# A change to a kernel

A Trainium2 kernel in Tile. Each change is traced through the code before it is run; then its result is given, and at the end why.

## The inputs

From the reference program:

~~~python
D_MODEL = 2048
BATCH = 1
SEQ = 128
DEPTH = 2
DEC_BATCH = 1
DEC_SEQ = 256
PAST_LEN = 128
GRID_W = 64
HEAD_DIM = 128
ROPE_QUARTER = HEAD_DIM // 4
ROPE_THETA = 10000.0
NORM_EPS = 1e-6
Q_BLOCK = 128
A_HEADS = 8
A_DK = 128
A_DV = 128
A_CHUNK = 32
A_W = A_HEADS * A_DV
B_HEADS = 8
B_KV_HEADS = 2
B_GROUP = B_HEADS // B_KV_HEADS
B_W = B_HEADS * HEAD_DIM
C_HEADS = 16
C_KV_HEADS = 4
C_GROUP = C_HEADS // C_KV_HEADS
C_W = C_HEADS * HEAD_DIM
WINDOW = 128
L0_SIZES = (A_HEADS * A_DK, A_HEADS * A_DK, A_HEADS * A_DK, A_W, A_W,
            B_W, B_KV_HEADS * HEAD_DIM, B_KV_HEADS * HEAD_DIM, B_W)
L0_IN = 3 * A_HEADS * A_DK + 2 * A_W + 2 * B_W + 2 * B_KV_HEADS * HEAD_DIM
L1_SIZES = (C_W, C_KV_HEADS * HEAD_DIM, C_KV_HEADS * HEAD_DIM, C_W)
L1_IN = 2 * C_W + 2 * C_KV_HEADS * HEAD_DIM
kernel_name = "hybrid_hgrn2_axialgqa_swa_prefix_dit_step"
_drawn_inputs = setup_inputs
def setup_inputs(seed: int = 0) -> dict:
    key = jax.random.key(seed)
    ks = jax.random.split(key, 32)
    D = D_MODEL
    def nrm(k, shape, s):
        return jax.random.normal(k, shape, jnp.float32) * s
    return {
        "x_prompt": nrm(ks[0], (BATCH, SEQ, D), 1.0),
        "x_sample": nrm(ks[1], (DEC_BATCH, DEC_SEQ, D), 1.0),
        "state_l0_hgrn": nrm(ks[2], (DEC_BATCH, 2, A_HEADS, A_DK, A_DV), 0.5),
        "cache_l0_k": nrm(ks[3], (DEC_BATCH, PAST_LEN, B_KV_HEADS, HEAD_DIM), 1.0),
        "cache_l0_v": nrm(ks[4], (DEC_BATCH, PAST_LEN, B_KV_HEADS, HEAD_DIM), 1.0),
        "cache_l1_k": nrm(ks[5], (DEC_BATCH, PAST_LEN, C_KV_HEADS, HEAD_DIM), 1.0),
        "cache_l1_v": nrm(ks[6], (DEC_BATCH, PAST_LEN, C_KV_HEADS, HEAD_DIM), 1.0),
        "c": nrm(ks[7], (DEC_BATCH, D), 1.0),
        "c_ctx": nrm(ks[8], (D,), 1.0),
        "lb_gamma": nrm(ks[9], (DEPTH + 1, 2, A_HEADS * A_DK), 0.1),
        "l0_norm": 1.0 + nrm(ks[10], (D,), 0.1),
        "l0_w_mod": nrm(ks[11], (D, 3 * D), D ** -0.5),
        "l0_b_mod": nrm(ks[12], (3 * D,), 0.02),
        "l0_w_in": nrm(ks[13], (D, L0_IN), D ** -0.5),
        "l0_w_out": nrm(ks[14], (A_W + B_W, D), (A_W + B_W) ** -0.5),
        "l0_a_onorm": 1.0 + nrm(ks[15], (A_DV,), 0.1),
        "l0_b_qnorm": 1.0 + nrm(ks[16], (HEAD_DIM,), 0.1),
        "l0_b_knorm": 1.0 + nrm(ks[17], (HEAD_DIM,), 0.1),
        "l1_norm": 1.0 + nrm(ks[18], (D,), 0.1),
        "l1_w_mod": nrm(ks[19], (D, 3 * D), D ** -0.5),
        "l1_b_mod": nrm(ks[20], (3 * D,), 0.02),
        "l1_w_in": nrm(ks[21], (D, L1_IN), D ** -0.5),
        "l1_w_out": nrm(ks[22], (C_W, D), C_W ** -0.5),
        "l1_c_qnorm": 1.0 + nrm(ks[23], (HEAD_DIM,), 0.1),
        "l1_c_knorm": 1.0 + nrm(ks[24], (HEAD_DIM,), 0.1),
        "l1_c_sink": nrm(ks[25], (C_HEADS,), 0.5),
    }
def setup_inputs(seed=0):
    import zlib
    import numpy as np
    out = dict(_drawn_inputs(seed))
    spreads = {}
    factors = {'state_l0_hgrn': 22.838,
     'cache_l0_k': 3.755,
     'cache_l0_v': 3.163,
     'l0_b_qnorm': 8.0,
     'l1_c_qnorm': 8.0,
     'l1_c_sink': 8.0}
    for name, (base, spread) in spreads.items():
        noise = np.random.default_rng([zlib.crc32(name.encode()), seed]).standard_normal(out[name].shape)
        drawn = base * np.exp(spread * noise) if base else spread * noise
        out[name] = jnp.asarray(drawn.astype(out[name].dtype))
    for name, factor in factors.items():
        out[name] = (out[name] * factor).astype(out[name].dtype)
    return out
~~~

## The kernel

This version passes the check below. Parts that the changes do not touch are left out, as marked.

~~~python
from contextlib import ExitStack
import concourse.bass as bass
import concourse.tile as tile
from concourse import mybir
from concourse._compat import with_exitstack
F32 = mybir.dt.float32
F32R = mybir.dt.float32r
U8 = mybir.dt.uint8
AF = mybir.ActivationFunctionType
ALU = mybir.AluOpType
AX = mybir.AxisListType
P = 128
D = 2048
KT = D // P
T = 384
EPS = 1e-6
NEG = -1e30
BOOST = 100000
RATE = 1.2
RATE0 = 0.6
RAWB = 4
HIB = 3
LOB = 2
T2B = 2
LAG = 2
PB = 2
SRAW = 3
RATE1 = 0.9
WEIGHT = 0.2
RATE2 = 0.6
RATE3 = 0.6
MRAWB = 2
START = ((0, 1), (1, 3), (3, 6), (6, 10), (10, 16))
C_ID, C_ONE, C_SCAN, C_SEL, C_ALL = 0, 128, 256, 640, 646
C_COS, C_SIN, C_ALL2 = 0, 256, 512
@with_exitstack
def trunk_kernel(ctx: ExitStack, tc: tile.TileContext, I, O):
    nc = tc.nc
    PSUM = bass.MemoryType.PSUM
    cpool = ctx.enter_context(tc.tile_pool(name="cpool", bufs=1))
    wpool = ctx.enter_context(tc.tile_pool(name="wpool", bufs=1))
    hpool = ctx.enter_context(tc.tile_pool(name="hpool", bufs=1))
    tpool = ctx.enter_context(tc.tile_pool(name="tpool", bufs=1))
    mpool = ctx.enter_context(tc.tile_pool(name="mpool", bufs=1))
    st_ctx = ctx.enter_context(ExitStack())
    spool = st_ctx.enter_context(tc.tile_pool(name="spool", bufs=1))
    psm = ctx.enter_context(tc.tile_pool(name="psm", bufs=4, space=PSUM))
    psx = ctx.enter_context(tc.tile_pool(name="psx", bufs=4, space=PSUM))
    uid = [0]
    def nm(s):
        uid[0] += 1
        return f"{s}_{uid[0]}"
    def px():
        return psx.tile([P, 512], F32, tag="px", name=nm("px"))
    def t6(tag, dt=F32):
        return tpool.tile([P, 1536], dt, tag=f"t{tag}", name=nm(f"t{tag}"))
    def small(n, tag="sm", bufs=3):
        return mpool.tile([P, n], F32, tag=f"{tag}{n}", name=nm(tag), bufs=bufs)
    queue, due, pace = [], [], [0.0, 0.0]
    def later(n, f):
        while len(due) <= n:
            due.append([])
        due[n].append(f)
    def step():
        if due:
            for f in due.pop(0):
                f()
        while queue:
            try:
                pace[0] -= WEIGHT * (next(queue[0]) or 0)
                return
            except StopIteration:
                queue.pop(0)
    def drain():
        while queue or due:
            step()
    ct = cpool.tile([P, C_ALL], F32, name="ct")
    nc.sync.dma_start(ct, I["consts"])
    ident = ct[:, C_ID:C_ID + P]
    ones = ct[:, C_ONE:C_ONE + P]
    one1 = ct[:, C_ONE:C_ONE + 1]
    scanm = ct[:, C_SCAN:C_SCAN + T]
    sel, sel4 = ct[:, C_SEL:C_SEL + 2], ct[:, C_SEL + 2:C_SEL + 6]
    nhalf = cpool.tile([P, 48], F32, name="nhalf")
    nc.vector.memset(nhalf, -0.5)
    def load_x(tag, g, eng):
        t = t6(tag).rearrange("p (b c) -> p b c", b=3)
        cs = slice(g * 512, (g + 1) * 512)
        eng.dma_start(t[:, 0, :], I["x_prompt"][0, :, cs])
        eng.dma_start(t[:, 1:3, :], I["x_sample"][0, :, cs].rearrange("(b p) c -> p b c", p=P))
        return t
    xs = [load_x("ABCD"[g], g, nc.sync) for g in range(4)]
    rowc = spool.tile([P, P], F32, name="rowc")
    rowa = spool.tile([P, P], F32, name="rowa")
    nc.scalar.dma_start(rowc[0:16, :], I["c_ctx"].rearrange("(k p) -> k p", p=P))
    nc.scalar.dma_start(rowc[16:32, :], I["c"][0].rearrange("(k p) -> k p", p=P))
    for l in range(2):
        nc.scalar.dma_start(rowa[64 * l:64 * l + 16, :], I[f"l{l}_norm"].rearrange("(k p) -> k p", p=P))
        nc.scalar.dma_start(rowa[64 * l + 16:64 * l + 64, :], I[f"l{l}_b_mod"].rearrange("(k p) -> k p", p=P))
    par = cpool.tile([P, 256], F32, name="par")
    def turn_rows(rows, n, c0):
        pt = px()
        nc.tensor.transpose(pt[:, 0:n], rows[0:n, :], ident[0:n, 0:n])
        nc.vector.tensor_copy(par[:, c0:c0 + n], pt[:, 0:n])
    gcol = [par[:, 128 + 64 * l:128 + 64 * l + 16] for l in range(2)]
    bcol = [par[:, 128 + 64 * l + 16:128 + 64 * l + 64] for l in range(2)]
    turn_rows(rowc, 32, 0)
    cs32 = spool.tile([P, KT * 32], F32, name="cs32").rearrange("p (k c) -> p k c", k=KT)
    nc.vector.memset(cs32, 0.0)
    th = small(32)
    nc.scalar.activation(th, par[:, 0:32], AF.Tanh, scale=0.5)
    nc.vector.scalar_tensor_tensor(out=th, in0=th, scalar=1.0, in1=par[:, 0:32], op0=ALU.add, op1=ALU.mult)
    csil = cpool.tile([P, KT, 2], F32, name="csil")
    thv = th.rearrange("p (c k) -> p k c", c=2)
    nc.vector.tensor_scalar(out=csil, in0=thv, scalar1=0.5, scalar2=None, op0=ALU.mult)
    nc.vector.tensor_copy(cs32[:, :, 0:2], csil)
    mk = cpool.tile([P, 4 * P], U8, name="mk")
    m_ge, m_le, m_gt, m_lt = (mk[:, i * P:(i + 1) * P] for i in range(4))
    lb = cpool.tile([P, 16], F32, name="lb")
    onh = cpool.tile([P, 1], F32, name="onh")
    nsink = cpool.tile([P, 16], F32, name="nsink")
    sink = cpool.tile([P, 16], F32, name="sink")
    def load_params():
        mkf = mpool.tile([P, 512], F32, tag="t2", bufs=T2B, name="mkf")
        nc.gpsimd.dma_start(mkf, I["masks"])
        nc.vector.tensor_copy(mk, mkf)
        rowb = spool.tile([P, P], F32, name="rowb")
# ... lines 128 to 133 left out
        lbe = spool.tile([P, 3, 16], F32, name="lbe")
# ... lines 135 to 146 left out
    def swap(out, a, b):
        for i in range(2):
            nc.vector.tensor_tensor(out=out[..., i, :], in0=a[..., 1 - i, :], in1=b[..., i, :], op=ALU.mult)
    def quart(ap):
        return ap.rearrange("p (a two q) -> p a two q", two=2, q=32)
    def rope_tables(w, cosb, sinb):
        wb = apool.tile([P, P], F32, tag=f"wb_{w[-5:]}", name=nm("wb"))
        nc.gpsimd.dma_start(wb, I[w].partition_broadcast(P))
        cw = apool.tile([P, 2, P], F32, tag=f"cw_{w[-5:]}", name=nm("cw"))
        sw = apool.tile([P, 2, P], F32, tag=f"sw_{w[-5:]}", name=nm("sw"))
        for b in range(2):
            nc.vector.tensor_tensor(out=cw[:, b], in0=cosb[:, b], in1=wb, op=ALU.mult)
            swap(quart(sw[:, b]), quart(wb), quart(sinb[:, b]))
        return wb, cw, sw
    modc = [cpool.tile([P, 48, 2], F32, name=f"modc{l}") for l in range(2)]
    acol = [cpool.tile([P, KT, 2], F32, name=f"acol{l}") for l in range(2)]
    def w_view(w, k0, nk, c0, n=512):
        return w[k0 * P:(k0 + nk) * P, c0:c0 + n].rearrange("(k p) c -> p k c", p=P)
    def mod_cols(l, k0, nk, cp):
        like = (lambda a: a.rearrange("p (h b) c -> p h b c", h=2)) if len(cp.shape) == 4 else (lambda a: a)
        nc.vector.tensor_tensor(
            out=like(modc[l][:, k0:k0 + nk, :]), in0=cp,
            in1=like(bcol[l][:, k0:k0 + nk].unsqueeze(2).broadcast_to([P, nk, 2])), op=ALU.add)
        if KT <= k0 < 2 * KT:
            q = slice(k0 - KT, k0 - KT + nk)
            nc.vector.scalar_tensor_tensor(
                out=acol[l][:, q, :], in0=modc[l][:, k0:k0 + nk, :], scalar=1.0,
                in1=gcol[l][:, q].unsqueeze(2).broadcast_to([P, nk, 2]), op0=ALU.add, op1=ALU.mult)
    csil_g = [csil, csil]
    def mod_acc(l, c0):
        acc = mpool.tile([P, 2, 1024], F32, tag="acc", name=nm("acc"))
        cs = csil_g[l] if c0 >= 2 * D else csil
        for kt in range(KT):
            raw = wpool.tile([P, 1024], F32, tag="mraw", bufs=MRAWB, name=nm("mraw"))
            nc.sync.dma_start(raw, I[f"l{l}_w_mod"][kt * P:kt * P + P, c0:c0 + 1024])
            for c in range(2):
                s = cs[:, kt, c:c + 1]
                if kt == 0:
                    nc.vector.tensor_scalar(out=acc[:, c], in0=raw, scalar1=s, scalar2=None, op0=ALU.mult)
                else:
                    nc.vector.scalar_tensor_tensor(out=acc[:, c], in0=raw, scalar=s, in1=acc[:, c],
                                                   op0=ALU.mult, op1=ALU.add)
            yield
        return acc
    def mod_part(l, k0):
        acc = yield from mod_acc(l, k0 * P)
        ps = px()
        for j in range(4):
            nc.tensor.matmul(ps[32 * j:32 * j + 32, :], lhsT=ones[:, 0:32],
                             rhs=acc[:, j % 2, 512 * (j // 2):512 * (j // 2) + 512], start=True, stop=True)
        ev = mpool.tile([P, 512], F32, tag="t2", bufs=T2B, name=nm("ev"))
        nc.scalar.copy(ev, ps)
        yield
        cp = px()
        for b in range(4):
            nc.tensor.matmul(cp[:, 4 * b:4 * b + 4], lhsT=ev[:, b * P:b * P + P], rhs=sel4, start=True, stop=True)
        mod_cols(l, k0, 8, cp[:, 0:16].rearrange("p (b h c) -> p h b c", b=4, h=2))
        yield
    gates = {}
    def mod_gates(l, g0, tags, ready):
        acc = yield from mod_acc(l, 2 * D + 512 * g0)
        while not ready[0]:
            yield
        for i in range(2):
            bb = mpool.tile([P, 512], F32, tag="t2", bufs=T2B, name=nm("bb"))
            c0 = 2 * D + 512 * (g0 + i)
            nc.gpsimd.dma_start(bb, I[f"l{l}_b_mod"][c0:c0 + 512].partition_broadcast(P))
            gb = t6(tags[i])[:, 0:1024].rearrange("p (c n) -> p c n", c=2)
            for c in range(2):
                ps = px()
                nc.tensor.matmul(ps, lhsT=ones, rhs=acc[:, c, 512 * i:512 * i + 512], start=True, stop=True)
                nc.vector.tensor_tensor(out=gb[:, c], in0=ps, in1=bb, op=ALU.add)
            gates[l, g0 + i] = gb
        yield
    mods, rows, now = [], [], []
    def unit():
        while now or rows or mods:
            if not now:
                now.append((rows or mods).pop(0))
            try:
                next(now[0])
                return
            except StopIteration:
                now.pop()
    def pump():
        pace[0] += pace[1]
        while pace[0] >= 1.0:
            unit()
            pace[0] -= 1.0
    def finish(key):
        while key not in gates:
            unit()
    def finish_mods():
        while mods or now:
            unit()
    def w_piece(pool, tag, bufs, w, kt, nk, c0, n):
        raw = pool.tile([P, nk, n], F32, tag=tag, bufs=bufs, name=nm("raw"))
        nc.sync.dma_start(raw, w_view(w, kt, nk, c0, n))
        hi = wpool.tile([P, nk, n], F32R, tag="whi", bufs=HIB, name=nm("whi"))
        nc.scalar.copy(hi, raw)
        lo = wpool.tile([P, nk, n], F32R, tag="wlo", bufs=LOB, name=nm("wlo"))
        nc.vector.tensor_tensor(out=lo, in0=raw, in1=hi.bitcast(F32), op=ALU.subtract)
        return hi, lo
    def group(w, c0, hq, fm, after=None, n=512):
        nt = 4 if fm else 3
        nk = 1024 // n
        ps = [psm.tile([P, 512], F32, tag="mm", name=nm("mm"))[:, 0:T if fm else n] for _ in range(nt)]
        for kt in range(0, KT, nk):
            hh, hl = hq[kt // 4]
            with tc.high_priority(BOOST):
                hi, lo = w_piece(wpool, "raw", RAWB, w, kt, nk, c0, n)
            for c in range(nt):
                cs = slice(c * P, c * P + P)
                for k in range(nk):
                    kq = kt % 4 + k
                    if fm:
                        ops = ((hi[:, k, cs], hh[:, kq]), (hi[:, k, cs], hl[:, kq]), (lo[:, k, cs], hh[:, kq]))
                    else:
                        ops = ((hh[:, kq, cs], hi[:, k]), (hh[:, kq, cs], lo[:, k]), (hl[:, kq, cs], hi[:, k]))
                    for i, (a, b) in enumerate(ops):
# ... lines 267 to 272 left out
        return ps
    def group_a(w, c0, hq, after=None):
        return group(w, c0, hq, True, after)
    def group_b(w, c0, hq, n=512):
        return group(w, c0, hq, False, n=n)
    def hq_tiles(q):
        return [hpool.tile([P, 4, T], F32R, tag=f"h{s}{q}", name=nm(f"h{s}{q}")) for s in ("h", "l")]
    def sum_sq(ss, x, g):
        for b in range(3):
            junk = mpool.tile([P, 512], F32, tag="t2", bufs=T2B, name=nm("junk"))
            nc.scalar.activation(junk[:, 0:x.shape[2]], x[:, b, :], AF.Square, accum_out=ss[:, b, g:g + 1])
    def turn_x(x, xt, copy):
        for k in range(xt.shape[1]):
            ps = px()
            for b in range(3):
                nc.tensor.transpose(ps[:, b * P:b * P + P], x[:, b, k * P:k * P + P], ident)
            copy(xt[:, k, :], ps[:, 0:T])
    def rpow(out, ss, n, eps):
        nc.vector.tensor_scalar(out=out, in0=ss, scalar1=1.0 / n, scalar2=eps, op0=ALU.mult, op1=ALU.add)
        nc.gpsimd.tensor_tensor(out=out, in0=out, in1=nhalf[:, 0:out.shape[1]], op=ALU.pow)
    def rstd_row(ss, rb=None):
        r = mpool.tile([P, 32], F32, tag="r", name=nm("r"))[:, 0:3]
        nc.vector.tensor_reduce(out=r, in_=ss, axis=AX.X, op=ALU.add)
        rpow(r, r, D, EPS)
        dg = mpool.tile([P, 3, P], F32, tag="t2", bufs=T2B, name=nm("dg"))
        for b in range(3):
            nc.vector.tensor_scalar(out=dg[:, b], in0=ident, scalar1=r[:, b:b + 1], scalar2=None, op0=ALU.mult)
        ps = px()
# ... lines 301 to 305 left out
    CT = ((0, slice(0, P)), (1, slice(P, T)))
    def modulate(l, q, xt, rb, hq=None, parts=((0, 4),)):
        hh, hl = hq_tiles(q) if hq is None else hq
        for k0, k1 in parts:
# ... lines 310 to 319 left out
    def modulate_quick(l, q, xt, rb):
        hh, hl = hq_tiles(q)
        for k in range(4):
            kt = 4 * q + k
            for c, s in CT:
                a, b = acol[l][:, kt, c:c + 1], modc[l][:, kt, c:c + 1]
                nc.vector.scalar_tensor_tensor(out=xt[:, k, s], in0=xt[:, k, s], scalar=a, in1=rb[:, s],
                                               op0=ALU.mult, op1=ALU.mult)
                nc.scalar.activation(hh[:, k, s], xt[:, k, s], AF.Identity, bias=b)
                nc.vector.scalar_tensor_tensor(out=hl[:, k, s], in0=xt[:, k, s], scalar=b,
                                               in1=hh[:, k, s].bitcast(F32), op0=ALU.add, op1=ALU.subtract)
        return hh, hl
    def split(dst, k, src, scale=None):
        hi, lo = dst[0][:, k], dst[1][:, k]
        if scale is None:
            nc.scalar.copy(hi, src)
            nc.vector.tensor_tensor(out=lo, in0=src, in1=hi.bitcast(F32), op=ALU.subtract)
        else:
            nc.scalar.activation(hi, src, AF.Copy, scale=scale)
            nc.vector.scalar_tensor_tensor(out=lo, in0=src, scalar=scale, in1=hi.bitcast(F32), op0=ALU.mult,
                                           op1=ALU.subtract)
    RS = 1.0 / P
    def k_prep(l, kv, kh, vv, tabs, pool, ck, cv):
        wb, cw, sw = tabs
        n = kh * P
        ss = small(3 * kh)
        for b in range(3):
            for h in range(kh):
                junk = mpool.tile([P, 512], F32, tag="t2", bufs=T2B, name=nm("junk"))
                nc.scalar.activation(junk[:, 0:P], kv[:, b, h * P:h * P + P], AF.Square,
                                     accum_out=ss[:, b * kh + h:b * kh + h + 1])
        rpow(ss, ss, P, EPS)
        kc = pool.tile([P, 768], F32, tag="p", bufs=PB, name=nm("ck"))
        nc.gpsimd.dma_start(kc[:, 0:n], ck[0].rearrange("s h d -> s (h d)"))
        for b in range(3):
            k3 = kv[:, b, 0:n].rearrange("p (h d) -> p h d", d=P)
            rb = ss[:, b * kh:(b + 1) * kh].unsqueeze(2).broadcast_to([P, kh, P])
            if b == 0:
                nc.vector.tensor_tensor(out=k3, in0=k3, in1=rb, op=ALU.mult)
                nc.vector.tensor_tensor(out=k3, in0=k3, in1=wb.unsqueeze(1).broadcast_to([P, kh, P]), op=ALU.mult)
            else:
                rope(kv[:, b, 0:n], kh, cw[:, b - 1], sw[:, b - 1])
                nc.vector.tensor_tensor(out=k3, in0=k3, in1=rb, op=ALU.mult)
            yield 0.8 * kh
        nc.gpsimd.dma_start(O[f"k{l}"][0].rearrange("s h d -> s (h d)"), kv[:, 0, 0:n])
        nc.gpsimd.dma_start(O[f"v{l}"][0].rearrange("s h d -> s (h d)"), vv[:, 0, :])
        kT = pool.tile([P, 4, 512], F32, tag="kT", name=nm("kT"))
        for h in range(kh):
            ps = px()
            for i, src in enumerate((kv[:, 1, :], kv[:, 2, :], kc, kv[:, 0, :])):
                nc.tensor.transpose(ps[:, i * P:i * P + P], src[:, h * P:h * P + P], ident)
            nc.scalar.copy(kT[:, h], ps)
        vc = pool.tile([P, 512], F32, tag="cv", name=nm("cv"))
        nc.gpsimd.dma_start(vc[:, 0:n], cv[0].rearrange("s h d -> s (h d)"))
        vs = [vv[:, 1, :], vv[:, 2, :], vc, vv[:, 0, :]]
        return kT, vs
    def rope(x, nh, cw, sw):
        x3 = x.rearrange("p (h d) -> p h d", d=P)
        t2 = mpool.tile([P, 512], F32, tag="t2", bufs=T2B, name=nm("t2"))
        xv = x.rearrange("p (h a two q) -> p h a two q", h=nh, two=2, q=32)
        tv = t2[:, 0:nh * P].rearrange("p (h a two q) -> p h a two q", h=nh, two=2, q=32)
        sv = sw.rearrange("p (a two q) -> p a two q", two=2, q=32).unsqueeze(1).broadcast_to([P, nh, 2, 2, 32])
        for i in range(2):
            nc.vector.tensor_tensor(out=tv[:, :, :, i, :], in0=xv[:, :, :, 1 - i, :], in1=sv[:, :, :, i, :], op=ALU.mult)
        nc.vector.tensor_tensor(out=x3, in0=x3, in1=cw.unsqueeze(1).broadcast_to([P, nh, P]), op=ALU.mult)
        nc.vector.tensor_tensor(out=x, in0=x, in1=t2[:, 0:nh * P], op=ALU.add)
    def q_prep(qr, tabs, tag):
        wb, cw, sw = tabs
        rs = small(12, "rs", 4)
        for b in range(3):
            for h in range(4):
                junk = mpool.tile([P, 512], F32, tag="t2", bufs=T2B, name=nm("junk"))
                nc.scalar.activation(junk[:, 0:P], qr[:, b, h * P:h * P + P], AF.Square,
                                     accum_out=rs[:, 4 * b + h:4 * b + h + 1])
        rpow(rs, rs, 1.0, P * EPS)
        nrs = small(12, "nrs", 4)
        nc.vector.tensor_scalar(out=nrs, in0=rs, scalar1=-1.0, scalar2=None, op0=ALU.mult)
        q3 = qr[:, 0, :].rearrange("p (h d) -> p h d", d=P)
        nc.vector.tensor_tensor(out=q3, in0=q3, in1=wb.unsqueeze(1).broadcast_to([P, 4, P]), op=ALU.mult)
        for b in (1, 2):
            rope(qr[:, b, :], 4, cw[:, b - 1], sw[:, b - 1])
            yield 2.6
        qT = t6(tag).rearrange("p (b c) -> p b c", b=3)
        for b in range(3):
            ps = px()
            for h in range(4):
                nc.tensor.transpose(ps[:, h * P:h * P + P], qr[:, b, h * P:h * P + P], ident)
            nc.scalar.copy(qT[:, b], ps)
        return qT, rs, nrs
    def attend(l, g, units, qT, rs, nrs, kT, vs, oT, pool, pttags):
        def scores(b, hs, ptt):
            n = P if b == 0 else T
            nh = len(hs)
            i = 4 * b + hs[0]
            p = pool.tile([P, 768], F32, tag="p", bufs=PB, name=nm("p"))[:, 0:nh * n].rearrange("p (h k) -> p h k", h=nh)
            mx, nb, sm = (small(nh, t, 4) for t in ("mx", "nb", "sum"))
            ss = []
            if b == 0:
                s = px()
                for j, h in enumerate(hs):
                    nc.tensor.matmul(s[:, j * P:j * P + P], lhsT=qT[:, b, h * P:h * P + P],
                                     rhs=kT[:, g, 3 * P:4 * P], start=True, stop=True)
                    ss.append(s[:, j * P:j * P + P])
                nc.vector.tensor_reduce(out=mx, in_=s.rearrange("p (h k) -> p h k", h=4), axis=AX.X, op=ALU.max)
            else:
                for j, h in enumerate(hs):
                    s = px()
                    nc.tensor.matmul(s[:, 0:n], lhsT=qT[:, b, h * P:h * P + P], rhs=kT[:, g, 0:n], start=True, stop=True)
                    if l == 1:
                        nc.vector.copy_predicated(s[:, P:2 * P] if b == 1 else s[:, 0:P], m_gt if b == 1 else m_lt, neg)
                    nc.vector.tensor_reduce(out=mx[:, j:j + 1], in_=s[:, 0:n], axis=AX.X, op=ALU.max)
                    ss.append(s[:, 0:n])
            nc.vector.tensor_tensor(out=nb, in0=mx, in1=nrs[:, i:i + nh], op=ALU.mult)
            if l == 1:
                sk = slice(4 * g + hs[0], 4 * g + hs[0] + nh)
                nc.vector.tensor_tensor(out=nb, in0=nb, in1=nsink[:, sk], op=ALU.min)
            for j in range(nh):
                nc.scalar.activation(p[:, j], ss[j], AF.Exp, bias=nb[:, j:j + 1], scale=rs[:, i + j:i + j + 1],
                                     accum_out=sm[:, j:j + 1])
            if l == 1:
                nc.vector.tensor_tensor(out=nb, in0=nb, in1=sink[:, sk], op=ALU.add)
                nc.scalar.activation(nb, nb, AF.Exp)
                nc.vector.tensor_tensor(out=sm, in0=sm, in1=nb, op=ALU.add)
            nc.vector.tensor_scalar(out=sm, in0=sm, scalar1=2.0, scalar2=None, op0=ALU.mult)
            nc.vector.reciprocal(sm, sm)
            for j in range(nh):
                nc.scalar.activation(p[:, j], p[:, j], AF.Copy, scale=sm[:, j:j + 1])
            later(LAG, lambda: turn(b, hs, p, ptt))
            if hs[-1] == 3:
                later(LAG + 1, lambda: values(b, ptt))
        def turn(b, hs, p, ptt):
            if b == 0:
                pp = px()
                for j in range(4):
                    nc.tensor.transpose(pp[:, j * P:j * P + P], p[:, j], ident)
                nc.scalar.copy(ptt[:, 0], pp)
                return
            for j, h in enumerate(hs):
                pp = px()
                for k in range(3):
                    nc.tensor.transpose(pp[:, k * P:k * P + P], p[:, j, k * P:k * P + P], ident)
                nc.scalar.copy(ptt[:, :, h * P:h * P + P], pp[:, 0:T].rearrange("p (k c) -> p k c", c=P))
        def values(b, ptt):
            ks = (3,) if b == 0 else (0, 1, 2)
            o = px()
            for j, kb in enumerate(ks):
                nc.tensor.matmul(o, lhsT=vs[kb][:, g * P:g * P + P], rhs=ptt[:, j], start=(j == 0), stop=(j == len(ks) - 1))
            nc.scalar.copy(oT[:, :, b * P:b * P + P], o.rearrange("p (h t) -> p h t", h=4))
        for b in units:
            ptt = t6(pttags[b % 2]).rearrange("p (k c) -> p k c", k=3)
            for hs in ((0, 1, 2, 3),) if b == 0 else ((0, 1), (2, 3)):
                scores(b, hs, ptt)
                yield 1.5
    def gate_fm(ps, out):
      with tc.high_priority(BOOST):
        nc.scalar.activation(out, ps, AF.Tanh, scale=0.5)
        nc.vector.scalar_tensor_tensor(out=out, in0=out, scalar=1.0, in1=ps, op0=ALU.add, op1=ALU.mult)
    ss0 = mpool.tile([P, 3, 4], F32, tag="ssx", name="ss0")
    xT = []
    for g in range(4):
        x = xs[g]
        sum_sq(ss0, x, g)
        xt = t6("EFGH"[g]).rearrange("p (k t) -> p k t", k=4)
        turn_x(x, xt, nc.vector.tensor_copy)
        xT.append(xt)
        if g == 2:
            turn_rows(rowa, P, 128)
    rb0 = rstd_row(ss0, spool.tile([P, T], F32, name="rb0"))
    W0 = I["l0_w_in"]
    vt = [None, None]
    def fm_tile(tag):
        return t6(tag).rearrange("p (h t) -> p h t", t=T)
    def tm_tile(tag):
        return t6(tag).rearrange("p (b c) -> p b c", b=3)
    h0 = [hq_tiles(q) for q in range(4)]
    lf = [[fm_tile("AB"[g]) for g in range(2)], [fm_tile("CD"[g]) for g in range(2)]]
    qs = [fm_tile("KL"[g]) for g in range(2)]
    first = [(lf[0][0], 1024), (lf[1][0], 2048), (lf[0][1], 1536), (lf[1][1], 2560), (qs[0], 0), (qs[1], 512)]
    def pairs(k0, k1):
        out = []
        while k0 < k1:
            out.append((k0, min(2, k1 - k0, 4 - k0 % 4)))
            k0 += out[-1][1]
        return out
    def start_group(acc, c0, k0, k1, copy):
        ps = [psm.tile([P, 512], F32, tag="mm", name=nm("mm")) for _ in range(4)]
        for kt, n in pairs(k0, k1):
            hi, lo = w_piece(spool, "sraw", SRAW, W0, kt, n, c0, 512)
            hh, hl = h0[kt // 4]
            for c in range(4):
                for k in range(n):
                    kq = kt % 4 + k
                    wh, wl = hi[:, k, c * P:c * P + P], lo[:, k, c * P:c * P + P]
                    nc.tensor.matmul(ps[c][:, 0:T], lhsT=wh, rhs=hh[:, kq], start=(kt + k == k0), stop=False)
                    nc.tensor.matmul(ps[c][:, 0:T], lhsT=wh, rhs=hl[:, kq], start=False, stop=False)
                    nc.tensor.matmul(ps[c][:, 0:T], lhsT=wl, rhs=hh[:, kq], start=False, stop=(kt + k == k1 - 1))
            yield
# ... lines 517 to 521 left out
    def start_mod(k0, k1):
        for k, nk in pairs(k0, k1):
            n, k8 = nk * P, 8 // nk
            ps = px()
            for part in range(2):
                for i in range(2 * nk):
                    raw = wpool.tile([P, k8, n], F32, tag="raw", bufs=RAWB, name=nm("mraw"))
# ... lines 529 to 535 left out
            ev = mpool.tile([P, 512], F32, tag="t2", bufs=T2B, name=nm("ev"))
# ... lines 537 to 545 left out
    def start_products(k0, k1):
        for acc, c0 in first:
            yield from start_group(acc, c0, k0, k1, k0 == 0)
# ... lines 549 to 551 left out
    for _ in start_mod(*phases[0]):
# ... lines 553 to 560 left out
        for j, _ in enumerate(start_products(k0, k1)):
# ... lines 562 to 565 left out
        for _ in nxt:
# ... lines 567 to 569 left out
    def evict_tm(ps, t):
        with tc.high_priority(BOOST):
            for b in range(3):
                nc.scalar.copy(t[:, b], ps[b])
    st_ctx.close()
    hg_ctx = ctx.enter_context(ExitStack())
    gpool = hg_ctx.enter_context(tc.tile_pool(name="hgpool", bufs=1))
    attz = [gpool.tile([P, 3, P], F32, name=f"attz{d}") for d in range(2)]
    for d in range(2):
        nc.vector.memset(attz[d], 0.0)
    sso = cpool.tile([P, 2, 3, 4], F32, name="sso")
# ... lines 581 to 598 left out
    def hgrn_heads(g):
        for h in range(4):
            hd = 4 * g + h
            s0 = gpool.tile([P, 2, P], F32, tag="s0", bufs=2, name=nm("s0"))
# ... lines 603 to 612 left out
    def hgrn_decay(g, h, d):
        fs, sc = (0, 1) if d == 0 else (1, 0)
        hg = gpool.tile([P, 3, T], F32, tag="hg", bufs=2, name=nm("hg"))
# ... lines 616 to 642 left out
        Q128 = gpool.tile([P, 2, P], F32, tag="q128", bufs=3, name=nm("q128"))
# ... lines 644 to 646 left out
        def mulb(out, a, f, n):
            nc.vector.tensor_tensor(out=out, in0=a, in1=f.broadcast_to([P, n, 64]), op=ALU.mult)
        kb = slice(0, 2) if d == 0 else slice(0, 3, 2)
# ... lines 650 to 658 left out
    def hgrn_att(g, h, dirs, hold):
# ... lines 660 to 674 left out
        hold["att"] = att = gpool.tile([P, 3, P], F32, tag="att", name=nm("att"))
        nc.vector.tensor_tensor(out=att, in0=attz[0], in1=attz[1], op=ALU.add)
        hold["k4t"] = k4t = gpool.tile([P, 4, P], F32, tag="k4t", name=nm("k4t"))
        nc.scalar.copy(k4t.rearrange("p i s -> p (i s)"), kt_ps)
    def hgrn_state(g, h, dirs, hold, s0):
        hc = slice(h * P, h * P + P)
# ... lines 681 to 684 left out
        so = gpool.tile([P, 2, P], F32, tag="so", name=nm("so"))
        nc.scalar.copy(so, uv[:, :, 0])
        nc.gpsimd.dma_start(O["state"][0, :, 4 * g + h].rearrange("s k v -> k s v"), so)
        hold["s1"] = s1 = gpool.tile([P, 2, P], F32, tag="s1", name=nm("s1"))
# ... lines 689 to 691 left out
    def hgrn_out(g, h, dirs, hold, s0):
        hc = slice(h * P, h * P + P)
        att, s1 = hold["att"], hold["s1"]
        o = px()
        for b in range(3):
            bs = slice(b * P, b * P + P)
            nc.tensor.matmul(o[:, bs], lhsT=att[:, b], rhs=vt[g][:, b, hc], start=True, stop=(b == 0))
            if b:
                f = b - 1
                nc.tensor.matmul(o[:, bs], lhsT=dirs[f][5][:, f], rhs=s0[:, f], start=False, stop=False)
                nc.tensor.matmul(o[:, bs], lhsT=dirs[1 - f][5][:, f], rhs=s1[:, 1 - f], start=False, stop=True)
        for b in range(3):
            junk = mpool.tile([P, 512], F32, tag="t2", bufs=T2B, name=nm("junk"))
            nc.scalar.activation(junk[:, 0:P], o[:, b * P:b * P + P], AF.Square, accum_out=sso[:, g, b, h:h + 1])
        nc.scalar.copy(vt[g][:, :, hc], o[:, 0:T].rearrange("p (b v) -> p b v", b=3))
    pace[1] = RATE
    queue.append(hgrn_prep(0))
    for g in range(2):
        vt[g] = tm_tile("GH"[g])
        evict_tm(group_b(W0, 3072 + 512 * g, h0), vt[g])
        queue.append(hgrn_heads(g))
        if g == 0:
            queue.append(hgrn_prep(1))
    qr = []
    for g in range(2):
        qr.append(tm_tile("FM"[g]))
        evict_tm(group_b(W0, 5120 + 512 * g, h0), qr[g])
    kv0 = tm_tile("E")
    evict_tm(group_b(W0, 6144, h0), kv0)
    drain()
    hg_ctx.close()
    apool = ctx.enter_context(tc.tile_pool(name="apool", bufs=1))
    neg = apool.tile([P, P], F32, name="neg")
    nc.vector.memset(neg, NEG)
    def tables(l, q, k, tag):
        ct2 = t6(tag)[:, 0:512]
        nc.gpsimd.dma_start(ct2, I["consts2"])
        cosb = ct2[:, 0:256].rearrange("p (b d) -> p b d", b=2)
        sinb = ct2[:, 256:512].rearrange("p (b d) -> p b d", b=2)
        return rope_tables(q, cosb, sinb), rope_tables(k, cosb, sinb)
    oA, oB = [vt[0], vt[1]], [fm_tile("AB"[g]) for g in range(2)]
    def attention0():
        tabq, tabk = tables(0, "l0_b_qnorm", "l0_b_knorm", "K")
        yield 2.5
        kT, vs = yield from k_prep(0, kv0, 2, kv0[:, :, 256:512], tabk, apool, I["cache_l0_k"], I["cache_l0_v"])
        yield
        for g in range(2):
            qT, rs, nrs = yield from q_prep(qr[g], tabq, "KL"[g])
            yield
            yield from attend(0, g, (0, 1, 2), qT, rs, nrs, kT, vs, oB[g], apool, "CD")
    queue.append(attention0())
    o0 = [None] * 4
    def norm_oA(g):
        r = small(12)
        rpow(r, sso[:, g].rearrange("p b h -> p (b h)"), P, EPS)
        o4 = oA[g].rearrange("p b (h v) -> p (b h) v", h=4)
        nc.vector.tensor_tensor(out=o4, in0=o4, in1=r.unsqueeze(2).broadcast_to([P, 12, P]), op=ALU.mult)
    for g in range(2):
        norm_oA(g)
        ps = group_b(W0, 4096 + 512 * g, h0)
        G = tm_tile("FM"[g])
# ... lines 753 to 755 left out
    def turn_oA(g):
        o0[g] = hq_tiles(g)
        for h in range(4):
            ps = px()
            for b in range(3):
                nc.tensor.transpose(ps[:, b * P:b * P + P], oA[g][:, b, h * P:h * P + P], ident)
            split(o0[g], h, ps[:, 0:T], onh)
    def split_all(dst, src):
        for h in range(4):
            split(dst, h, src[:, h])
    def gate_heads(ps, o):
        gs = []
        for h in range(4):
            G = mpool.tile([P, 512], F32, tag="t2", bufs=T2B, name=nm("gt"))[:, 0:T]
            gate_fm(ps[h][:, 0:T], G)
            nc.vector.tensor_tensor(out=o[:, h], in0=o[:, h], in1=G, op=ALU.mult)
    def after0(q):
        if q < 2:
            turn_oA(q)
        if q == 2:
            o0[2] = hq_tiles(2)
            split_all(o0[2], oB[0])
    gate_heads(group_a(W0, 6656, h0), oB[0])
    drain()
    ready0 = [True]
    rows.append(mod_gates(0, 0, "KL", ready0))
    pace[1] = RATE1
    gate_heads(group_a(W0, 7168, h0, after0), oB[1])
# ... lines 784 to 786 left out
    ss1 = mpool.tile([P, 3, 5], F32, tag="ssy", name="ss1")
    yT = [fm_tile("EFGH"[g]) for g in range(4)]
    COLS = [(512 * g, 512) for g in range(3)] + [(1536, 256), (1792, 256)]
    for i, (c0, n) in enumerate(COLS):
# ... lines 791 to 793 left out
        ps = group_b(I["l0_w_out"], c0, o0, n)
        finish((0, g))
        gb = gates[0, g]
        if g == 0:
            rows.append(mod_gates(0, 2, "KM", ready0))
        if o == 0:
            y4 = tm_tile("AB"[g % 2])
        y, xo = y4[:, :, o:o + n], x[:, :, o:o + n]
        with tc.high_priority(BOOST):
            for b in range(3):
                nc.vector.tensor_tensor(out=y[:, b], in0=ps[b], in1=gb[:, min(b, 1), o:o + n], op=ALU.mult)
        with tc.high_priority(BOOST if i == 4 else 0):
            for b in range(3):
                nc.vector.tensor_tensor(out=y[:, b], in0=y[:, b], in1=xo[:, b], op=ALU.add)
            sum_sq(ss1, y, i)
        nc.gpsimd.dma_start(y1d[:, c0:c0 + n].rearrange("(b p) c -> p b c", p=P), y)
        yt = yT[g][:, o // P:(o + n) // P]
        if i < 4:
            later(0, lambda y=y, yt=yt: turn_x(y, yt, nc.scalar.copy))
        else:
            with tc.high_priority(BOOST):
                turn_x(y, yt, nc.vector.tensor_copy)
    finish_mods()
    h1 = []
    def next_h1(q):
        with tc.high_priority(BOOST):
            h1.append(modulate(1, q, yT[q], rb1, None, ((0, 2), (2, 4))))
    with tc.high_priority(BOOST):
        rb1 = rstd_row(ss1)
        h1.append(modulate_quick(1, 0, yT[0], rb1))
    next_h1(1)
    csil_g[1] = mpool.tile([P, KT, 2], F32, tag="r", name="csil1")
    nc.vector.tensor_copy(csil_g[1], csil)
    W1 = I["l1_w_in"]
    pace[1] = RATE2
    tabq, tabk = tables(1, "l1_c_qnorm", "l1_c_knorm", "K")
    k1 = tm_tile("A")
    evict_tm(group(W1, 2048, h1, False, lambda q: next_h1(q + 2) if q < 2 else None), k1)
    v1 = tm_tile("M")
    evict_tm(group_b(W1, 2560, h1), v1)
    oC = [fm_tile("EFGH"[g]) for g in range(4)]
    kv1 = {}
    ready1 = [False]
    def prep1():
        kv1["k"], kv1["v"] = yield from k_prep(1, k1, 4, v1, tabk, apool, I["cache_l1_k"], I["cache_l1_v"])
        rows.append(mod_gates(1, 0, "AB", ready1))
        yield
    def attention1(g, qr):
        qT, rs, nrs = yield from q_prep(qr, tabq, "D")
        yield
        yield from attend(1, g, (0, 1, 2), qT, rs, nrs, kv1["k"], kv1["v"], oC[g], apool, "KL")
    queue.append(prep1())
    for g in range(4):
        qr = tm_tile("BC"[g % 2])
        evict_tm(group_b(W1, 512 * g, h1), qr)
        queue.append(attention1(g, qr))
    o1 = [None] * 4
    def after1(q):
        if q < 3:
            o1[q] = hq_tiles(q)
            split_all(o1[q], oC[q])
    for g in range(4):
        if g == 3:
            drain()
            ready1[0] = True
            rows.append(mod_gates(1, 2, "CK", ready1))
            pace[1] = RATE3
        gate_heads(group_a(W1, 3072 + 512 * g, h1, after1 if g == 3 else None), oC[g])
    o1[3] = hq_tiles(3)
    split_all(o1[3], oC[3])
    for c0, n in COLS:
        g, o = c0 // 512, c0 % 512
        if o == 0:
            y4 = tm_tile("DL"[g % 2])
            nc.gpsimd.dma_start(y4, y1d[:, c0:c0 + 512].rearrange("(b p) c -> p b c", p=P))
        ps = group_b(I["l1_w_out"], c0, o1, n)
        finish((1, g))
        gb = gates[1, g]
        for b in range(3):
            y = y4[:, b, o:o + n]
            t = mpool.tile([P, 512], F32, tag="t2", bufs=T2B, name=nm("t2"))[:, 0:n]
            nc.vector.tensor_tensor(out=t, in0=ps[b], in1=gb[:, min(b, 1), o:o + n], op=ALU.mult)
            nc.vector.tensor_tensor(out=y, in0=y, in1=t, op=ALU.add)
            cs = slice(c0, c0 + n)
            dst = O["y_prompt"][0, :, cs] if b == 0 else O["y_sample"][0, (b - 1) * P:b * P, cs]
            nc.sync.dma_start(dst, y)
_INS = ['x_prompt', 'x_sample', 'state_l0_hgrn', 'cache_l0_k', 'cache_l0_v', 'cache_l1_k', 'cache_l1_v', 'c', 'c_ctx',
        'lb_gamma', 'l0_norm', 'l0_w_mod', 'l0_b_mod', 'l0_w_in', 'l0_w_out', 'l0_a_onorm', 'l0_b_qnorm', 'l0_b_knorm',
        'l1_norm', 'l1_w_mod', 'l1_b_mod', 'l1_w_in', 'l1_w_out', 'l1_c_qnorm', 'l1_c_knorm', 'l1_c_sink']
_OUTS = [("y_prompt", (1, 128, 2048)), ("y_sample", (1, 256, 2048)), ("state", (1, 2, 8, 128, 128)),
         ("k0", (1, 128, 2, 128)), ("v0", (1, 128, 2, 128)), ("k1", (1, 128, 4, 128)), ("v1", (1, 128, 4, 128))]
def _constants():
# ... lines 886 to 888 left out
    t[:, C_ONE:C_ONE + P] = 1.0
    t2 = np.zeros((P, C_ALL2), np.float32)
    t[:, C_SCAN:C_SCAN + T] = (np.arange(T) % 64 != 0).astype(np.float32)
    for c in range(2):
# ... lines 893 to 906 left out
def _program(shapes):
    import concourse.bacc as _bacc
    nc = _bacc.Bacc("TRN2", target_bir_lowering=False, num_devices=1)
    I = {n: nc.dram_tensor(f"in_{n}_dram", s, d, kind="ExternalInput").ap() for n, (s, d) in shapes.items()}
    O = {n: nc.dram_tensor(f"out_{i}_dram", s, F32, kind="ExternalOutput").ap() for i, (n, s) in enumerate(_OUTS)}
    with tile.TileContext(nc) as tc:
        trunk_kernel(tc, I, O)
    return nc
def kernel(**inputs):
    import numpy as _np
    from concourse.bass_utils import run_bass_kernel_spmd as _run
    consts, consts2, masks = _constants()
    arrays = {f"in_{n}_dram": _np.ascontiguousarray(inputs[n]) for n in _INS}
    arrays["in_consts_dram"], arrays["in_consts2_dram"], arrays["in_masks_dram"] = consts, consts2, masks
    shapes = {n[3:-5]: (a.shape, mybir.dt.from_np(a.dtype)) for n, a in arrays.items()}
    r = _run(_program(shapes), [arrays], core_ids=[0])
    return tuple(r.results[0][f"out_{i}_dram"] for i in range(len(_OUTS)))
~~~

## The check

Each version is built for the chip and then run in the instruction-level simulator with its race detector on. The run must end, and the outputs must be finite and agree with the reference within bounds. A version can fail by a data race, a semaphore race, a deadlock, NaN or inf, wrong values, a read of memory that it has not written, or a refusal by the build. The simulator fills memory that was never written with NaN and refuses most reads of bytes that still belong to an earlier tile. Tile gives a tile its slot at its first write; tiles of one tag take their slots in the order in which the code first writes them, while other ready work may be reordered; a deadlock over slots is found when the kernel is built.

## Change 1, to the kernel above

~~~diff
--- before.py
+++ after.py
@@ -78,6 +78,8 @@
     nc.sync.dma_start(ct, I["consts"])
     ident = ct[:, C_ID:C_ID + P]
     ones = ct[:, C_ONE:C_ONE + P]
+    ones_r = cpool.tile([P, P], F32R, name="ones_r")
+    nc.vector.tensor_copy(ones_r, ones)
     one1 = ct[:, C_ONE:C_ONE + 1]
     scanm = ct[:, C_SCAN:C_SCAN + T]
     sel, sel4 = ct[:, C_SEL:C_SEL + 2], ct[:, C_SEL + 2:C_SEL + 6]
@@ -214,7 +216,12 @@
             gb = t6(tags[i])[:, 0:1024].rearrange("p (c n) -> p c n", c=2)
             for c in range(2):
                 ps = px()
-                nc.tensor.matmul(ps, lhsT=ones, rhs=acc[:, c, 512 * i:512 * i + 512], start=True, stop=True)
+                a = acc[:, c, 512 * i:512 * i + 512]
+                hi, lo = (mpool.tile([P, 512], F32R, tag="t2", bufs=T2B, name=nm("hl")) for _ in range(2))
+                nc.scalar.copy(hi, a)
+                nc.vector.tensor_tensor(out=lo, in0=a, in1=hi.bitcast(F32), op=ALU.subtract)
+                nc.tensor.matmul(ps, lhsT=ones_r, rhs=hi, start=True, stop=False)
+                nc.tensor.matmul(ps, lhsT=ones_r, rhs=lo, start=False, stop=True)
                 nc.vector.tensor_tensor(out=gb[:, c], in0=ps, in1=bb, op=ALU.add)
             gates[l, g0 + i] = gb
         yield
@@ -383,7 +390,7 @@
             nc.vector.tensor_tensor(out=tv[:, :, :, i, :], in0=xv[:, :, :, 1 - i, :], in1=sv[:, :, :, i, :], op=ALU.mult)
         nc.vector.tensor_tensor(out=x3, in0=x3, in1=cw.unsqueeze(1).broadcast_to([P, nh, P]), op=ALU.mult)
         nc.vector.tensor_tensor(out=x, in0=x, in1=t2[:, 0:nh * P], op=ALU.add)
-    def q_prep(qr, tabs, tag):
+    def q_prep(qr, tabs, tag, qlo=None):
         wb, cw, sw = tabs
         rs = small(12, "rs", 4)
         for b in range(3):
@@ -399,14 +406,21 @@
         for b in (1, 2):
             rope(qr[:, b, :], 4, cw[:, b - 1], sw[:, b - 1])
             yield 2.6
-        qT = t6(tag).rearrange("p (b c) -> p b c", b=3)
+        qT = t6(tag, F32 if qlo is None else F32R).rearrange("p (b c) -> p b c", b=3)
         for b in range(3):
             ps = px()
             for h in range(4):
                 nc.tensor.transpose(ps[:, h * P:h * P + P], qr[:, b, h * P:h * P + P], ident)
-            nc.scalar.copy(qT[:, b], ps)
+            nc.scalar.copy(qT[:, b] if qlo is None or b else qT[:, b].bitcast(F32), ps)
+            if qlo is not None and b:
+                nc.vector.tensor_tensor(out=qlo[:, b - 1], in0=ps, in1=qT[:, b].bitcast(F32), op=ALU.subtract)
         return qT, rs, nrs
-    def attend(l, g, units, qT, rs, nrs, kT, vs, oT, pool, pttags):
+    def products(out, terms):
+        ops = [o for ah, al, bh, bl in terms for o in ((ah, bh), (ah, bl), (al, bh))]
+        for i, (a, b) in enumerate(ops):
+            nc.tensor.matmul(out, lhsT=a, rhs=b, start=(i == 0), stop=(i == len(ops) - 1))
+    def attend(l, g, units, qT, rs, nrs, kT, vs, oT, pool, pttags, low=None):
+        q0 = qT[:, 0] if low is None else qT[:, 0].bitcast(F32)
         def scores(b, hs, ptt):
             n = P if b == 0 else T
             nh = len(hs)
@@ -417,14 +431,18 @@
             if b == 0:
                 s = px()
                 for j, h in enumerate(hs):
-                    nc.tensor.matmul(s[:, j * P:j * P + P], lhsT=qT[:, b, h * P:h * P + P],
+                    nc.tensor.matmul(s[:, j * P:j * P + P], lhsT=q0[:, h * P:h * P + P],
                                      rhs=kT[:, g, 3 * P:4 * P], start=True, stop=True)
                     ss.append(s[:, j * P:j * P + P])
                 nc.vector.tensor_reduce(out=mx, in_=s.rearrange("p (h k) -> p h k", h=4), axis=AX.X, op=ALU.max)
             else:
                 for j, h in enumerate(hs):
                     s = px()
-                    nc.tensor.matmul(s[:, 0:n], lhsT=qT[:, b, h * P:h * P + P], rhs=kT[:, g, 0:n], start=True, stop=True)
+                    hc = slice(h * P, h * P + P)
+                    if low is None:
+                        nc.tensor.matmul(s[:, 0:n], lhsT=qT[:, b, hc], rhs=kT[:, g, 0:n], start=True, stop=True)
+                    else:
+                        products(s[:, 0:n], ((qT[:, b, hc], low["q"][:, b - 1, hc], low["k"][:, 0], low["k"][:, 1]),))
                     if l == 1:
                         nc.vector.copy_predicated(s[:, P:2 * P] if b == 1 else s[:, 0:P], m_gt if b == 1 else m_lt, neg)
                     nc.vector.tensor_reduce(out=mx[:, j:j + 1], in_=s[:, 0:n], axis=AX.X, op=ALU.max)
@@ -452,21 +470,34 @@
                 pp = px()
                 for j in range(4):
                     nc.tensor.transpose(pp[:, j * P:j * P + P], p[:, j], ident)
-                nc.scalar.copy(ptt[:, 0], pp)
+                nc.scalar.copy(ptt[0][:, 0], pp)
                 return
             for j, h in enumerate(hs):
                 pp = px()
                 for k in range(3):
                     nc.tensor.transpose(pp[:, k * P:k * P + P], p[:, j, k * P:k * P + P], ident)
-                nc.scalar.copy(ptt[:, :, h * P:h * P + P], pp[:, 0:T].rearrange("p (k c) -> p k c", c=P))
+                pv = pp[:, 0:T].rearrange("p (k c) -> p k c", c=P)
+                hi = ptt[0][:, :, h * P:h * P + P]
+                nc.scalar.copy(hi, pv)
+                if low is not None:
+                    nc.vector.tensor_tensor(out=ptt[1][:, :, h * P:h * P + P], in0=pv, in1=hi.bitcast(F32),
+                                            op=ALU.subtract)
         def values(b, ptt):
-            ks = (3,) if b == 0 else (0, 1, 2)
+            gc = slice(g * P, g * P + P)
             o = px()
-            for j, kb in enumerate(ks):
-                nc.tensor.matmul(o, lhsT=vs[kb][:, g * P:g * P + P], rhs=ptt[:, j], start=(j == 0), stop=(j == len(ks) - 1))
+            if b and low is not None:
+                products(o, [(low["v"][0][:, j, gc], low["v"][1][j][:, gc], ptt[0][:, j], ptt[1][:, j])
+                             for j in range(3)])
+            else:
+                ks = (3,) if b == 0 else (0, 1, 2)
+                for j, kb in enumerate(ks):
+                    nc.tensor.matmul(o, lhsT=vs[kb][:, gc], rhs=ptt[0][:, j], start=(j == 0), stop=(j == len(ks) - 1))
             nc.scalar.copy(oT[:, :, b * P:b * P + P], o.rearrange("p (h t) -> p h t", h=4))
         for b in units:
-            ptt = t6(pttags[b % 2]).rearrange("p (k c) -> p k c", k=3)
+            if low is None:
+                ptt = (t6(pttags[b % 2]).rearrange("p (k c) -> p k c", k=3),)
+            else:
+                ptt = [t6(t, F32R if b else F32).rearrange("p (k c) -> p k c", k=3) for t in pttags[0:2 if b else 1]]
             for hs in ((0, 1, 2, 3),) if b == 0 else ((0, 1), (2, 3)):
                 scores(b, hs, ptt)
                 yield 1.5
@@ -838,10 +869,23 @@
         kv1["k"], kv1["v"] = yield from k_prep(1, k1, 4, v1, tabk, apool, I["cache_l1_k"], I["cache_l1_v"])
         rows.append(mod_gates(1, 0, "AB", ready1))
         yield
+        vh = t6("A", F32R).rearrange("p (b c) -> p b c", b=3)
+        kv1["vs"] = vh, [v.bitcast(F32R) for v in kv1["v"][0:3]]
+        for j in range(3):
+            v = kv1["v"][j]
+            nc.scalar.copy(vh[:, j], v)
+            nc.vector.tensor_tensor(out=kv1["vs"][1][j], in0=v, in1=vh[:, j].bitcast(F32), op=ALU.subtract)
+        yield 1.8
     def attention1(g, qr):
-        qT, rs, nrs = yield from q_prep(qr, tabq, "D")
-        yield
-        yield from attend(1, g, (0, 1, 2), qT, rs, nrs, kv1["k"], kv1["v"], oC[g], apool, "KL")
+        qlo = apool.tile([P, 2, 512], F32R, tag="qlo", name=nm("qlo"))
+        qT, rs, nrs = yield from q_prep(qr, tabq, "D", qlo)
+        khl = apool.tile([P, 2, T], F32R, tag="khl", name=nm("khl"))
+        k = kv1["k"][:, g, 0:T]
+        nc.scalar.copy(khl[:, 0], k)
+        nc.vector.tensor_tensor(out=khl[:, 1], in0=k, in1=khl[:, 0].bitcast(F32), op=ALU.subtract)
+        yield 1.7
+        low = {"q": qlo, "k": khl, "v": kv1["vs"]}
+        yield from attend(1, g, (0, 1, 2), qT, rs, nrs, kv1["k"], kv1["v"], oC[g], apool, "KL", low)
     queue.append(prep1())
     for g in range(4):
         qr = tm_tile("BC"[g % 2])
~~~

### Trace

**Step 1. The diff in order.**
- Constants: new `ones_r`, `cpool`, [P,128] F32R, 512 bytes per partition, copied by VectorE from `ct`.
- `mod_gates`: the fp32 matmul becomes two F32R matmuls on `hi` and `lo`. Both are [P,512] F32R tiles of tag `t2` with `bufs=T2B`.
- `q_prep`: optional `qlo`; `qT` (tag `tD` in layer 1) becomes F32R.
- New `products`, and in `attend` the argument `low` and the view `q0`. `ptt` becomes a tuple or list; layer 1 takes `tK` and `tL` together for b = 1, 2.
- `prep1`: `vh` in `tA` as F32R, and low parts of V written in place.
- `attention1`: `qlo` 4096 bytes and `khl` 3072 bytes in `apool`, one buffer each.

**Step 2. `ones_r`.** `nc.vector.tensor_copy(ones_r, ones)` reads `ct` after the DMA `nc.sync.dma_start(ct, I["consts"])`, a tracked dependency. It writes F32R from F32, SBUF to SBUF. The value 1.0 survives rounding. Closed.

**Step 3. `mod_gates`, the tag `t2`.** How many `t2` tiles are live at once? `T2B = 2`, and the diff does not alter it. For i = 0, in code order:
- `bb = mpool.tile([P, 512], F32, tag="t2", bufs=T2B, ...)`, first written by `nc.gpsimd.dma_start(bb, ...)`.
- c = 0: `hi` is first written by `nc.scalar.copy(hi, a)`.
- c = 0: `lo` is first written by `nc.vector.tensor_tensor(out=lo, in0=a, in1=hi.bitcast(F32), op=ALU.subtract)`.
- The matmuls read `hi` and then `lo` into `ps`.
- `nc.vector.tensor_tensor(out=gb[:, c], in0=ps, in1=bb, op=ALU.add)` reads `bb`, for c = 0 and again for c = 1.

Slots go in the order of first writes. Once earlier `t2` tiles are released, `bb` takes one slot and `hi` the other. `lo` needs a third, or the release of one of the two.

Can `hi` be released before `lo` is written? No: the subtract that first writes `lo` itself reads `hi`, and the matmul with `rhs=hi` reads it as well.

Can `bb` be released? Its last reader is the add for c = 1. Even the add for c = 0 reads `ps`, which is complete only after the matmul with `rhs=lo`. That matmul needs `lo` written. So `lo` waits for `bb`, `bb` waits for the adds, and the adds wait for `lo`.

Could reordering help by writing `bb` later? Tiles of one tag are first written in code order, so `bb` precedes `hi` and `lo`. The cycle stands in the first trip, i = 0 and c = 0; c = 1 and i = 1 are never reached.

Is this path executed? `rows.append(mod_gates(0, 0, "KL", ready0))` has `ready0 = [True]`, and `finish((0, g))` drives `unit()` until `gates[0, 0]` exists. So it is traced unconditionally, first in layer 0 and again in layer 1.

**Step 4. Does the passing code hold three `t2` tiles anywhere?** There `mod_gates` held only `bb`. `rope` holds one `t2`, `gate_heads` one `G`, `mod_part` one `ev`. None needs a third, so two slots sufficed before and the constant is not contradicted.

**Step 5. `q_prep` and `q0`.** For b = 0 the copy writes `qT[:, b].bitcast(F32)` and `q0` reads the same bytes as F32, against fp32 `kT`. For b = 1, 2 the copy rounds into F32R, and `qlo[:, b - 1]` takes `ps` minus that: one PSUM input and one SBUF input, legal on VectorE. Indices 0 and 1 fit `[P, 2, 512]`.

**Step 6. Slots of `ptt` in layer 1.** With `LAG = 2`, scores of b = 0 at step s put its turn at s+3 and its values at s+4. The first turn of b = 1, from step s+1, is also at s+4 but was appended after the values. So `tK` is read before its next tile is written. Values of b = 1 and the first turn of b = 2 meet at s+6 in the same order. The next group's `qT`, `qlo` and `khl` are written at s+7 or later, while the last score matmuls reading the old ones are traced at s+4. No cycle appears.

**Step 7. `products`.** Scores give three terms, values nine, with `start` only on the first and `stop` on the last, into a whole `px` bank. The Trainium skill's PSUM page states that the first matmul clears the bank's bits over the quadrants it writes and later ones then add. A single group occupies each bank, so that holds.

**Step 8. `vh` and V in place.** `vh` takes `tA` after `k1`, whose readers all lie in `k_prep`. The gate tile of `mod_gates(1, 0, "AB", ready1)` comes only once `drain()` has run and `ready1` is set. The low part overwrites V blocks 1, 2 and the cache; b = 0 uses block 3, which is untouched, and `O["v1"]` gets only `vv[:, 0, :]`. All bytes are written before `products` reads them.

**Step 9. Space.** Visible pools at the `apool` phase, in bytes: `wpool` 45056, `hpool` 49152, `tpool` eleven tags 67584, `mpool` about 14496, `cpool` about 6304, `apool` 29184. The sum is 211776, against about 208 KiB. The left-out lines, including those of `rstd_row`, may add tiles, so the total cannot be closed; it is a possible refusal and not a shown one.

**Step 10. Weighing.** The slot cycle of step 3 is certain on every schedule and rests on printed lines alone: three tiles of `t2` must be alive together and there are two slots. Space is only a possibility. The other slots show no fault. The forecast is that the build finds a deadlock over the `t2` slots in `mod_gates`.

Verdict before the run: it deadlocks (chance of passing: 3 in 100).

### Result

The version deadlocked.

~~~text
DeadlockException: Deadlock detected!
Tile acc_1196_6583 (needed by I-6586, InstTensorScalarPtr from kernel.py::187) is waiting for a slot of tag 'acc' of pool 'mpool' (bufs=1); all of that tag's slots are held by acc_1075_5912.
Tile mraw_1205_6640 (needed by I-6641, InstDMACopy from kernel.py::183) is waiting for a slot of tag 'mraw' of pool 'wpool' (bufs=2); all of that tag's slots are held by mraw_1197_6584, mraw_1201_6612.
Tile tD_1290_7100 (needed by I-7101, InstDMACopy from kernel.py::91) is waiting for a slot of tag 'tD' of pool 'tpool' (bufs=1); all of that tag's slots are held by tD_1185_6533.
Tile tC_1229_6794 (needed by I-6795, InstDMACopy from kernel.py::91) is waiting for a slot of tag 'tC' of pool 'tpool' (bufs=1); all of that tag's slots are held by tC_1129_6251.
Tile hl_1169_6486 (needed by I-6488, InstTensorTensor from kernel.py::222) is waiting for a slot of tag 't2' of pool 'mpool' (bufs=2); all of that tag's slots are held by bb_1165_6481, hl_1168_6485.
Tile whi_1207_6646 (needed by I-6647, InstTensorCopy from kernel.py::253) is waiting for a slot of tag 'whi' of pool 'wpool' (bufs=3); all of that tag's slots are held by whi_1190_6541, whi_1199_6590, whi_1203_6618.
Tile wlo_1204_6620 (needed by I-6621, InstTensorTensor from kernel.py::255) is waiting for a slot of tag 'wlo' of pool 'wpool' (bufs=2); all of that tag's slots are held by wlo_1191_6543, wlo_1200_6592.
Tile mm_1187_6537 (needed by I-6551, InstMatmult from kernel.py::274) is waiting for a slot of tag 'mm' of pool 'psm' (bufs=4); all of that tag's slots are held by mm_1130_6254, mm_1131_6255, mm_1132_6256, mm_1186_6536.
Tile raw_1217_6724 (needed by I-6725, InstDMACopy from kernel.py::251) is waiting for a slot of tag 'raw' of pool 'wpool' (bufs=4); all of that tag's slots are held by raw_1202_6616, raw_1206_6644, raw_1209_6668, raw_1213_6696.
If the tiles on a line above must be live at the same time, raise bufs= for their tag or give some of them another tag.
[cut]
~~~

## Why change 1 failed

Another version passed the same check. Against the failing version (the hunks that bear on the fault; 8 others are left out):

~~~diff
--- before.py
+++ after.py
@@ -210,19 +210,20 @@
         while not ready[0]:
             yield
         for i in range(2):
-            bb = mpool.tile([P, 512], F32, tag="t2", bufs=T2B, name=nm("bb"))
             c0 = 2 * D + 512 * (g0 + i)
-            nc.gpsimd.dma_start(bb, I[f"l{l}_b_mod"][c0:c0 + 512].partition_broadcast(P))
             gb = t6(tags[i])[:, 0:1024].rearrange("p (c n) -> p c n", c=2)
+            for c in range(2):
+                nc.gpsimd.dma_start(gb[:, c], I[f"l{l}_b_mod"][c0:c0 + 512].partition_broadcast(P))
             for c in range(2):
                 ps = px()
                 a = acc[:, c, 512 * i:512 * i + 512]
-                hi, lo = (mpool.tile([P, 512], F32R, tag="t2", bufs=T2B, name=nm("hl")) for _ in range(2))
+                hi = mpool.tile([P, 512], F32R, tag="t2", bufs=T2B, name=nm("ahi"))
                 nc.scalar.copy(hi, a)
+                lo = mpool.tile([P, 512], F32R, tag="t2", bufs=T2B, name=nm("alo"))
                 nc.vector.tensor_tensor(out=lo, in0=a, in1=hi.bitcast(F32), op=ALU.subtract)
                 nc.tensor.matmul(ps, lhsT=ones_r, rhs=hi, start=True, stop=False)
                 nc.tensor.matmul(ps, lhsT=ones_r, rhs=lo, start=False, stop=True)
-                nc.vector.tensor_tensor(out=gb[:, c], in0=ps, in1=bb, op=ALU.add)
+                nc.vector.tensor_tensor(out=gb[:, c], in0=ps, in1=gb[:, c], op=ALU.add)
             gates[l, g0 + i] = gb
         yield
     mods, rows, now = [], [], []
~~~

The fault is a deadlock over the two slots of tag `t2` in `mod_gates`. In code order the first writes are `nc.gpsimd.dma_start(bb, ...)`, then `nc.scalar.copy(hi, a)`, then the subtract into `lo`.

With `T2B = 2`, `bb` and `hi` fill both slots. `hi` cannot be released, because the subtract that first writes `lo` reads it. `bb` cannot be released, because both adds `in0=ps, in1=bb` read it, and the first add needs the `ps` that the matmul with `rhs=lo` completes. So `lo` waits on `bb`, and `bb` waits on `lo`.

The message names exactly this: `hl_1169_6486`, needed by an `InstTensorTensor`, waits for `t2` while `bb_1165_6481` and `hl_1168_6485` hold it. The other lines, such as the second `acc` waiting for `acc_1075_5912`, are likely the work stalled behind it. The deciding rule is the stated one: a tile gets its slot at its first write, in code order within a tag.

The repair drops `bb`. The bias goes by DMA into `gb[:, c]`, and the add reads `in1=gb[:, c]`. Within `mod_gates` only `hi` and `lo` then take `t2`, and no third tile of the tag has to stay live beside them, so the cycle is cured, not hidden. Splitting the paired allocation into two lines does not matter, since slots follow first writes.

On a chip. The build stops while the instructions are being ordered, so no program exists and nothing reaches a chip.

The trace in hindsight. The forecast was right. Step 3 decided it, and its pair of holders, `bb` and the first `hi`, is the pair the message prints. The name counters run 1165, 1168, 1169, with the gate tile and `px` between, which fits its "i = 0 and c = 0".

The sums of step 9 recount to 211776 with small tiles padded to 32 bytes.

Step 9 rests on left-out lines, as it says; the stop came over slots, and the printed part of the message reports no lack of space. The result does not test steps 5 to 8 on layer 1: no simulator run of this version exists, so its bitcast operands and in-place V are not run.

To carry over. When a change adds temporaries to a shared Tile tag, list every tile of that tag still awaiting a reader at each first write. If the slots are all held and every holder has a reader that depends on the tile being written, the build deadlocks.
